# A change to a kernel

A Trainium2 kernel in Tile. Each change is traced through the code before it is run; then its result is given, and at the end why.

## The inputs

From the reference program:

~~~python
D_MODEL = 1024
BATCH = 1
SEQ = 512
DEPTH = 1
HEAD_DIM = 64
N_DIFF_HEADS = (D_MODEL // 2) // (2 * HEAD_DIM)
N_DIL_HEADS = (D_MODEL // 2) // HEAD_DIM
DIFF_WIDTH = N_DIFF_HEADS * 2 * HEAD_DIM
DIL_WIDTH = N_DIL_HEADS * HEAD_DIM
MIX_WIDTH = DIFF_WIDTH + DIL_WIDTH
D_FF = 256 * ((8 * D_MODEL // 3 + 255) // 256)
DILATED_CONFIGS = ((128, 1), (512, 4), (2048, 16))
NUM_BUCKETS = 32
MAX_DISTANCE = 2048
N_BIAS_COLS = 2 * N_DIFF_HEADS + N_DIL_HEADS
Q_BLOCK = 128
EPS = 1e-6
kernel_name = 'hybrid_diffattn_dilated_macaron'
_drawn_inputs = setup_inputs
def setup_inputs(seed: int = 0) -> dict:
    key = jax.random.key(seed)
    ks = jax.random.split(key, 20)
    f32 = jnp.float32
    nrm = lambda k, shape, scale: jax.random.normal(k, shape, f32) * scale
    gain = lambda k, shape: 1.0 + 0.05 * jax.random.normal(k, shape, f32)
    return {
        'x': jax.random.normal(ks[0], (BATCH, SEQ, D_MODEL), f32),
        'ffn1_norm': gain(ks[1], (DEPTH, D_MODEL)),
        'ffn1_w_gate': nrm(ks[2], (DEPTH, D_MODEL, D_FF), D_MODEL ** -0.5),
        'ffn1_w_up': nrm(ks[3], (DEPTH, D_MODEL, D_FF), D_MODEL ** -0.5),
        'ffn1_w_down': nrm(ks[4], (DEPTH, D_FF, D_MODEL), D_FF ** -0.5),
        'mix_norm': gain(ks[5], (DEPTH, D_MODEL)),
        'w_in': nrm(ks[6], (DEPTH, D_MODEL, 3 * MIX_WIDTH), D_MODEL ** -0.5),
        'lambda_q1': nrm(ks[7], (DEPTH, HEAD_DIM), 0.1),
        'lambda_k1': nrm(ks[8], (DEPTH, HEAD_DIM), 0.1),
        'lambda_q2': nrm(ks[9], (DEPTH, HEAD_DIM), 0.1),
        'lambda_k2': nrm(ks[10], (DEPTH, HEAD_DIM), 0.1),
        'subln_gain': gain(ks[11], (DEPTH, 2 * HEAD_DIM)),
        'w_out': nrm(ks[12], (DEPTH, MIX_WIDTH, D_MODEL), MIX_WIDTH ** -0.5),
        'ffn2_norm': gain(ks[13], (DEPTH, D_MODEL)),
        'ffn2_w_gate': nrm(ks[14], (DEPTH, D_MODEL, D_FF), D_MODEL ** -0.5),
        'ffn2_w_up': nrm(ks[15], (DEPTH, D_MODEL, D_FF), D_MODEL ** -0.5),
        'ffn2_w_down': nrm(ks[16], (DEPTH, D_FF, D_MODEL), D_FF ** -0.5),
        'rel_bias': nrm(ks[17], (NUM_BUCKETS, N_BIAS_COLS), 0.3),
        'final_norm': gain(ks[18], (D_MODEL,)),
    }
def setup_inputs(seed=0):
    import zlib
    import numpy as np
    out = dict(_drawn_inputs(seed))
    spreads = {}
    factors = {'lambda_k1': 25.056,
     'lambda_q2': 27.944,
     'lambda_k2': 42.028,
     'ffn2_norm': 3.125,
     'lambda_q1': 8.0,
     'mix_norm': 3.91}
    for name, (base, spread) in spreads.items():
        noise = np.random.default_rng([zlib.crc32(name.encode()), seed]).standard_normal(out[name].shape)
        drawn = base * np.exp(spread * noise) if base else spread * noise
        out[name] = __import__('jax').numpy.asarray(drawn.astype(out[name].dtype))
    for name, factor in factors.items():
        out[name] = (out[name] * factor).astype(out[name].dtype)
    return out
~~~

## The kernel

This version passes the check below. Parts that the changes do not touch are left out, as marked.

~~~python
# ... lines 1 to 3 stand in the diff
import concourse.bacc as _bacc
import concourse.bass as bass
import concourse.tile as _tile
from concourse import mybir
from concourse._compat import with_exitstack
from concourse.bass_utils import run_bass_kernel_spmd as _run
from concourse.masks import make_identity
F32 = mybir.dt.float32
F32R = mybir.dt.float32r
# ... lines 13 to 16 left out
P = 128
S = 512
D = 1024
FF = 2816
KD = D // P
JF = FF // P
HD = 64
NQ = S // P
EPS = 1e-6
LAM0 = 0.8 - 0.6 * math.exp(-0.3 * 0)
NB = 32
MAXD = 2048
RL = 640
BIG = 1.0e30
LAM_MAX = 1.0e30
WARM = 7
# ... lines 33 to 53 stand in the diff
    def slot(i, nm, dt=F32):
        return sl.tile([P, S], dt, tag=f"slot{i}", name=nm)
    def mm_bank(nm):
        return pp.tile([P, S], F32, tag="mm", name=nm, bufs=4)
    cp.tile([P, 96], F32, tag="pad", name="pad")
    xh = [cp.tile([P, S], F32R, tag=f"xh{k}", name=f"xh{k}") for k in range(KD)]
    xl = [cp.tile([P, S], F32R, tag=f"xl{k}", name=f"xl{k}") for k in range(KD)]
    sq = cp.tile([P, S], F32, tag="sq", name="sq")
    ones_m = cp.tile([P, P], F32, tag="ones", name="ones_m")
    ident = cp.tile([P, P], F32, tag="ident", name="ident")
    x = [None] + [cp.tile([P, S], F32, tag=f"x{k}", name=f"x{k}")[:] for k in range(1, KD)]
# ... lines 65 to 81 stand in the diff
        T.matmul(po, wh, mh, start=first, stop=False, skip_group_check=on)
        T.matmul(po, wh, ml, start=False, stop=False, skip_group_check=on)
        T.matmul(po, wl, mh, start=False, stop=last, skip_group_check=on)
    def gain(norm, k):
        return sm[:, norm * KD + k:norm * KD + k + 1]
    def split_x(k, norm, h, l, both=False):
        g = gain(norm, k)
        if both:
            A.activation(h[:, :256], x[k][:, :256], AF.Copy, scale=g)
            V.tensor_scalar_mul(h[:, 256:], x[k][:, 256:], g)
        else:
            A.activation(h[:], x[k], AF.Copy, scale=g)
        V.scalar_tensor_tensor(l[:], x[k], g, h[:].bitcast(F32), op0=ALU.mult, op1=ALU.subtract)
# ... lines 95 to 97 left out
    def square_x(k):
        if k == 0:
            A.activation(sq[:], x[k], AF.Square)
        else:
            t = tp.tile([P, S], F32, tag="ob", name=f"sqt{k}")
            A.activation(t[:], x[k], AF.Square)
            G.tensor_tensor(sq[:], sq[:], t[:], op=ALU.add)
# ... lines 105 to 121 left out
    def rstd(nm, res):
        def means():
            ps = pp.tile([P, S], F32, tag="s", name=f"st_{nm}", bufs=2)
            for i in range(NQ):
                T.matmul(ps[:, i:i + 1], sq[:, i * P:(i + 1) * P], ones_d[:, 0:1],
                         start=True, stop=True)
            v = sp.tile([P, NQ], F32, tag="nv", name=f"nv_{nm}")
            V.tensor_scalar_add(v[:], ps[:, :NQ], EPS)
            y = rsqrt_small(v[:], NQ, nm)
            col = res["col"] = sp.tile([P, NQ], F32, tag="rcol", name=f"rcol_{nm}")
            V.tensor_copy(col[:], y)
            dg = res["dg"] = tp.tile([P, S], F32, tag="ptb", name=f"dg_{nm}")
            for i in range(NQ):
                V.tensor_scalar_mul(dg[:, i * P:(i + 1) * P], ident[:], col[:, i:i + 1])
        def spread():
            pb = pp.tile([P, S], F32, tag="s", name=f"bc_{nm}", bufs=2)
            T.matmul(pb[:], ones_m[:], res["dg"][:], start=True, stop=True)
# ... lines 139 to 145 stand in the diff
        def activated(j, t):
            h = ah[j] = slot(j, f"ah{nm}{j}", F32R)
            l = al[j] = slot(JF + j, f"al{nm}{j}", F32R)
            A.copy(h[:], t[:])
            V.tensor_tensor(l[:], t[:], h[:].bitcast(F32), op=ALU.subtract)
        def gate(j, pg, pu):
            t1 = tp.tile([P, S], F32, tag="ptb", name=f"t1{nm}{j}")
            if j < n0:
                bc = res["bc"]
                V.tensor_tensor(t1[:], pg[:], bc[:], op=ALU.mult)
                A.activation(t1[:], t1[:], AF.Silu)
                t2 = tp.tile([P, S], F32, tag="ob", name=f"t2{nm}{j}")
# ... lines 158 to 163 left out
        def normed_x(p):
            for k in (2 * p, 2 * p + 1):
                n = slot(8 + k, f"nx{nm}{k}")
                nx.append(n)
                V.scalar_tensor_tensor(n[:], x[k], gain(norm, k), res["bc"][:],
                                       op0=ALU.mult, op1=ALU.mult)
# ... lines 170 to 176 stand in the diff
            tl.extend(t[:, :4 * HS] for t in rows)
            th.extend(more[:, 4 * p * HS:4 * (p + 1) * HS] for p in range(3))
            th.append([t[:, 4 * HS:] for t in rows])
        def normed_t(p):
            if p == 0:
# ... lines 182 to 191 stand in the diff
                    A.copy(th[p][:, c], t[:])
                    V.tensor_tensor(tl[p][:, c], t[:], th[p][:, c].bitcast(F32), op=ALU.subtract)
                else:
                    for q, u in enumerate((u0, u1)):
                        h = th[p][2 * i + q]
# ... lines 197 to 283 stand in the diff
            else:
                pg = mm_bank(f"pg{nm}{j}")
                pu = mm_bank(f"pu{nm}{j}")
            for hf in range(2):
                wh, wl = get_w(wgu[j, hf], f"gu{nm}{j}_{hf}")
                for kk in range(4):
                    k = hf * 4 + kk
                    for c, pt in ((0, pg), (1, pu)):
                        o = kk * 256 + c * P
                        mm3(pt[:], wh[:, o:o + P], wl[:, o:o + P], mv[0][k][:], mv[1][k][:],
                            k == 0, k == KD - 1)
                    if (j, k) in hooks:
# ... lines 296 to 326 stand in the diff
    one = sp.tile([P, 1], F32, tag="one", name="one", bufs=1)
    A.copy(one[:], ones_d[:])
    warm = pp.tile([P, S], F32, tag="s", name="warm", bufs=2)
    for i in range(WARM):
# ... lines 331 to 333 left out
    early = early_x("a")
    def add_square(k):
        V.tensor_tensor(sq[:], sq[:], sqts[k][:], op=ALU.add)
# ... lines 337 to 344 stand in the diff
                    nc.sync.dma_start(x0[:], xs)
                else:
                    nc.sync.dma_start(x[k], xT[(k - 1) * P:k * P, :])
# ... lines 348 to 360 left out
                for j in range(2):
                    for c in range(2):
                        o = kk * 512 + (2 * j + c) * P
                        mm3(heads[j][c][:], h[:, o:o + P], l[:, o:o + P],
                            early[0][k][:], early[1][k][:], k == 0, k == KD - 1)
        add_square(KD - 1)
# ... lines 367 to 379 stand in the diff
            T.matmul(pb[:16, :320], rb[:], oh[:, c0:c0 + 320], start=True, stop=True)
            V.tensor_tensor(bv[:, c0:c0 + 320], ac[:, c0:c0 + 320], pb[:16, :320],
                            op=ALU.subtract)
        nc.gpsimd.dma_start(dt_[:], bv)
# ... lines 384 to 386 left out
        nc.sync.dma_start(b[:], bass.AP(tensor=ap.tensor, offset=ap.offset,
                                        ap=[[1, P], [1, S]]))
        return b
# ... lines 390 to 399 stand in the diff
    V.tensor_tensor(lp, lt[:, 0:2, :], lt[:, 2:4, :], op=ALU.mult)
    ls = sp.tile([P, 2], F32, tag="lme", name="ls", bufs=1)
    V.reduce_sum(ls[:], lp, axis=AX.X)
# ... lines 403 to 423 left out
    at = {}
    def put(t, rank, f, *a):
        at.setdefault(t, []).append((rank, f, a))
    units, chunks = [], []
    held = {}
# ... lines 429 to 432 left out
    def load(n):
        if n < len(units) and n not in loaded:
            loaded[n] = load_w(*units[n])
            ready[n] = loaded[n][1:]
    def high(n, c):
        raw, h, l = loaded[n]
        A.copy(h[:, c:c + 512], raw[:, c:c + 512])
    def low(n, c):
        raw, h, l = loaded[n]
        V.tensor_tensor(l[:, c:c + 512], raw[:, c:c + 512], h[:, c:c + 512].bitcast(F32),
                        op=ALU.subtract)
    def prep(n, now=False):
# ... lines 445 to 460 left out
        st = {}
# ... lines 462 to 487 left out
        st = {}
# ... lines 489 to 548 left out
        st = {}
# ... lines 550 to 587 left out
            ptb = tp.tile([P, S], F32, tag="ptb", name=f"ptb{u}{m}{i}", bufs=2)
# ... lines 589 to 600 left out
            ob_ = tp.tile([P, S], F32, tag="ob", name=f"ob{u}")
# ... lines 602 to 614 left out
        def scale(a=0, b=NQ):
# ... lines 616 to 680 left out
        wh, wl = ready[wo_units[m]]
# ... lines 682 to 694 left out
    means, spread = rstd("n2", held)
# ... lines 696 to 702 left out
    with tc.manual_schedule(engines={mybir.EngineType.PE, mybir.EngineType.DVE,
                                     mybir.EngineType.Activation}):
# ... lines 705 to 728 left out
    early = early_x("b")
# ... lines 730 to 734 left out
    for m in range(WO, KD):
        if m > WO:
            prep(wo_units[m], True)
# ... lines 738 to 815 stand in the diff
    n = np.maximum(n, 0)
    ex = NB // 2
    nf = np.maximum(n, 1).astype(np.float32)
# ... lines 819 to 822 left out
def _shape_constants():
# ... lines 824 to 826 left out
    onehot = ((np.arange(NB)[:, None] == b[None, :]) & ok[None, :]).astype(np.float32)
    mult = ((d <= 128) * 1 + (d % 4 == 0) * 1 + (d % 16 == 0) * 1) * ok
    addc = np.zeros((16, RL), np.float32)
# ... lines 830 to 832 left out
def kernel(x, ffn1_norm, ffn1_w_gate, ffn1_w_up, ffn1_w_down, mix_norm, w_in,
# ... lines 834 to 836 left out
    def pair_tiles(l, r):
        n = l.shape[1] // P
        t = np.stack([a(l).reshape(2, 4, P, n, P), a(r).reshape(2, 4, P, n, P)], axis=0)
        return np.ascontiguousarray(t.transpose(4, 1, 3, 2, 0, 5)).reshape(n, 2, P, 1024)
    def col_tiles(w):
        k = w.shape[0] // P
# ... lines 843 to 852 stand in the diff
                              .transpose(0, 4, 1, 3, 2, 5)).reshape(4, 2, P, 1024)
    gcol = lambda g: a(g).reshape(KD, P).T
    smalls = np.concatenate([gcol(ffn1_norm), gcol(mix_norm), gcol(ffn2_norm), gcol(final_norm),
                             a(subln_gain).reshape(P, 1)], axis=1)
    lams = np.concatenate([a(lambda_q1), a(lambda_q2), a(lambda_k1), a(lambda_k2)], axis=1)
    xT = a(x[0]).T
    onehot, addc = _shape_constants()
    wgu1 = pair_tiles(a(ffn1_w_gate[0]), a(ffn1_w_up[0]))
    wf = wgu1[:2].reshape(2, 2, P, 2, 2, 256).transpose(1, 3, 2, 4, 0, 5).reshape(4, P, 1024)
    arrays = {
        "xs": np.ascontiguousarray(np.concatenate([xT[:P], smalls], axis=1)),
        "xT": np.ascontiguousarray(xT[P:]),
# ... lines 865 to 877 stand in the diff
        "addc": addc,
    }
    nc = _bacc.Bacc("TRN2", target_bir_lowering=False, num_devices=1,
                    dynamic_dma_scratch_size=4096)
    args = [nc.dram_tensor(n + "_dram", arrays[n].shape, mybir.dt.from_np(arrays[n].dtype),
                           kind="ExternalInput").ap() for n in _INS]
    args.append(nc.dram_tensor("out_0_dram", _OUT_SHAPE, F32, kind="ExternalOutput").ap())
# ... lines 885 to 888 left out
~~~

## The check

Each version is built for the chip and then run in the instruction-level simulator with its race detector on. The run must end, and the outputs must be finite and agree with the reference within bounds. A version can fail by a data race, a semaphore race, a deadlock, NaN or inf, wrong values, a read of memory that it has not written, or a refusal by the build. The simulator fills memory that was never written with NaN and refuses most reads of bytes that still belong to an earlier tile. Tile gives a tile its slot at its first write; tiles of one tag take their slots in the order in which the code first writes them, while other ready work may be reordered; a deadlock over slots is found when the kernel is built. The race detector takes semaphore waits and drains, with what follows from them, as order. Queue order serves between TensorE's matmuls and transposes, except in the row-tile case below; on another engine it does not order a compute instruction's write after an earlier compute instruction's read, whatever the distance. It also counts as data races, when nothing orders them, two engines on one PSUM bank and 32-partition quadrant, reads included; two matmuls from different row tiles of one tiling mode into one bank and quadrant; and two Pool instructions in which different Q7 cores both read or both write the same 16 partitions, the cores being counted from each operand's start partition. A wait on an engine's compute instruction covers its earlier compute instructions. Most reads of SBUF or PSUM bytes last written under another tensor's name are refused, padding included.

## Change 1, to the kernel above

~~~diff
--- before.py
+++ after.py
@@ -1,3 +1,4 @@
+import heapq
 import math
 from contextlib import ExitStack
 import numpy as np
@@ -33,21 +34,30 @@
 DIRECT = (0, 7)
 EARLY = (5, 3)
 PAIRED = (6, 4)
+PLAIN = 6
+SEVEN = (("a11", "w", "b11"), ("s3", "z", "t3"), ("s2", "x", "t2"), ("a12", "w", "b21"),
+         ("s1", "y", "t1"), ("a22", "x", "t4"), ("s4", "y", "b22"))
+LAST_SEVEN = SEVEN[:4] + (SEVEN[5], SEVEN[4], SEVEN[6])
+PAIR_SLOTS = ((6, 7, 16, 17, 18, 19, 20), (28, 29, 30, 31, 32, 33, 21),
+              (34, 35, 36, 37, 38, 39, 40), (41, 42, 12, 13, 43, 14, 15))
+GROUP_SUMS = (((8, 9), (10, 11), (8, 9), (10, 11)), ((8, 9), (10, 11), (0, 1), (2, 3)))
+STEP, PLAIN_STEP = 1410, 4080
 HS = S // 2
+ODD = 8
 F32_MAX = 3.4028234e38
 PSUM = bass.MemoryType.PSUM
 DRAM = bass.MemoryType.DRAM
 OFF = [0, 128, 384, 768]
 @with_exitstack
-def tile_macaron(ctx: ExitStack, tc, xs, xT, wf, wgu1, wst1, wd1, wqk, wv, wo, wgu2, wst2, wd2,
-                 lams, relb, onehot, addc, out):
+def tile_macaron(ctx: ExitStack, tc, xs, xT, wf, wgu1, wst1, wd1, wdg1, wqk, wv, wo, wgu2, wst2, wd2,
+                 wdg2, lams, relb, onehot, addc, out):
     nc = tc.nc
     V, A, G, T = nc.vector, nc.scalar, nc.gpsimd, nc.tensor
     ctx.enter_context(tc.manual_schedule(engines={mybir.EngineType.PE}))
     cp = ctx.enter_context(tc.tile_pool(name="cp", bufs=1))
     sl = ctx.enter_context(tc.tile_pool(name="sl", bufs=1))
+    tp = ctx.enter_context(tc.tile_pool(name="tp", bufs=2))
     wp = ctx.enter_context(tc.tile_pool(name="wp", bufs=3))
-    tp = ctx.enter_context(tc.tile_pool(name="tp", bufs=2))
     sp = ctx.enter_context(tc.tile_pool(name="sp", bufs=4))
     pp = ctx.enter_context(tc.tile_pool(name="pp", bufs=4, space=PSUM))
     dp = ctx.enter_context(tc.tile_pool(name="dp", bufs=1, space=DRAM))
@@ -65,17 +75,21 @@
     x0 = sp.tile([P, S + 4 * KD + 1], F32, tag="x0", name="x0", bufs=1)
     sm = x0[:, S:]
     x[0] = x0[:, :S]
-    def load_w(src, nm, n=1024):
+    w_all = wp.tile([P, 6 * 1024 + ODD], F32R, tag="w", name="w", bufs=1)
+    w_used = [0]
+    def w_place(shift=0):
+        o = w_used[0] % 3 * 1024 + shift
+        w_used[0] += 1
+        return w_all[:, o:o + 1024], w_all[:, 3072 + o:4096 + o]
+    def load_w(src, nm, n=1024, shift=0):
         raw = wp.tile([P, 1024], F32, tag="raw", name=f"raw_{nm}")
         nc.sync.dma_start(raw[:, :n], src)
-        h = wp.tile([P, 1024], F32R, tag="wh", name=f"wh_{nm}")
-        l = wp.tile([P, 1024], F32R, tag="wl", name=f"wl_{nm}")
-        return raw, h, l
+        return (raw, *w_place(shift))
     def split_w(raw, h, l, a, b):
         A.copy(h[:, a:b], raw[:, a:b])
         V.tensor_tensor(l[:, a:b], raw[:, a:b], h[:, a:b].bitcast(F32), op=ALU.subtract)
-    def get_w(src, nm, n=1024):
-        raw, h, l = load_w(src, nm, n)
+    def get_w(src, nm, n=1024, shift=0):
+        raw, h, l = load_w(src, nm, n, shift)
         split_w(raw, h, l, 0, n)
         return h, l
     def mm3(po, wh, wl, mh, ml, first, last, on=False):
@@ -139,7 +153,8 @@
             bc = res["bc"] = cp.tile([P, S], F32, tag="rbc", name=f"rbc_{nm}")
             V.tensor_copy(bc[:], pb[:])
         return means, spread
-    def ffn(wgu, wst, wd, n0, n1, norm, early, res, nm, hooks, first=None, last_halves=None):
+    def ffn(wgu, wst, wd, wdg, n0, n1, norm, early, res, nm, hooks, ended, first=None,
+            bias=None, last=None):
         eh, el = early
         ah, al, due = [None] * JF, [None] * JF, []
         nx, th, tl = [], [], []
@@ -170,7 +185,6 @@
                 A.copy(xh[k][:], n[:])
                 V.tensor_tensor(xl[k][:], n[:], xh[k][:].bitcast(F32), op=ALU.subtract)
         def t_places():
-            tp.tile([P, 8], F32, tag="odd", name=f"odd{nm}", bufs=1)
             rows = [tp.tile([P, 5 * HS], F32R, tag=f"pr{p % 2}", name=f"tt{nm}{p}")
                     for p in range(4)]
             more = tp.tile([P, 12 * HS], F32R, tag="tx", name=f"tx{nm}", bufs=1)
@@ -182,10 +196,12 @@
                 t_places()
             t0, t1 = nx[2 * p], nx[2 * p + 1]
             u0, u1 = slice(0, HS), slice(HS, S)
-            V.tensor_tensor(t0[:, u0], t0[:, u1], t0[:, u0], op=ALU.subtract)
+            V.tensor_tensor(t0[:, u0], t0[:, u0], t0[:, u1], op=ALU.subtract)
             V.tensor_tensor(t0[:, u1], t1[:, u1], t0[:, u1], op=ALU.subtract)
-            V.tensor_tensor(t1[:, u1], t1[:, u1], t0[:, u0], op=ALU.subtract)
-            V.tensor_tensor(t1[:, u0], t1[:, u0], t1[:, u1], op=ALU.subtract)
+            V.scalar_tensor_tensor(t1[:, u1], t1[:, u1], -1.0, t0[:, u0],
+                                   op0=ALU.mult, op1=ALU.subtract)
+            V.scalar_tensor_tensor(t1[:, u0], t1[:, u1], -1.0, t1[:, u0],
+                                   op0=ALU.mult, op1=ALU.subtract)
             for i, t in enumerate((t0, t1)):
                 c = slice(i * S, (i + 1) * S)
                 if p < 3:
@@ -197,87 +213,324 @@
                         A.copy(h, t[:, u])
                         V.tensor_tensor(tl[p][:, i * S + q * HS:i * S + (q + 1) * HS], t[:, u],
                                         h.bitcast(F32), op=ALU.subtract)
-        def block(k, half):
-            c = slice(half * HS, (half + 1) * HS)
-            return xh[k][:, c], xl[k][:, c]
-        def pair(j):
-            src = [wst[j + i - n1] for i in range(2)]
-            ups = [up(j + i, src[i][1]) for i in range(2)] if j == n1 else []
-            (r0, h0, l0), (r1, h1, l1) = [load_w(src[i][0], f"sg{nm}{j + i}") for i in range(2)]
-            u0, u1 = slice(0, 512), slice(512, 1024)
-            h2, l2, h3, l3 = [wp.tile([P, 1024], F32R, tag=t, name=f"{t}_{i}{nm}{j}")
-                              for i in (2, 3) for t in ("wh", "wl")]
-            s1 = tp.tile([P, S], F32, tag="ob", name=f"s1{nm}{j}")
-            s2 = tp.tile([P, S], F32, tag="ob", name=f"s2{nm}{j}")
-            def split(t, h, l):
-                A.copy(h, t)
-                V.tensor_tensor(l, t, h.bitcast(F32), op=ALU.subtract)
-                return h, l
-            a11 = split(r0[:, u0], h0[:, u0], l0[:, u0])
-            V.tensor_tensor(s1[:], r1[:, u0], r1[:, u1], op=ALU.add)
-            V.tensor_tensor(s2[:], s1[:], r0[:, u0], op=ALU.subtract)
-            w2 = split(s2[:], h0[:, u1], l0[:, u1])
-            w1 = split(s1[:], h1[:, u0], l1[:, u0])
-            V.tensor_tensor(r1[:, u0], r0[:, u0], r1[:, u0], op=ALU.subtract)
-            w3 = split(r1[:, u0], h1[:, u1], l1[:, u1])
-            a12 = split(r0[:, u1], h2[:, u0], l2[:, u0])
-            V.tensor_tensor(s2[:], r0[:, u1], s2[:], op=ALU.subtract)
-            a22 = split(r1[:, u1], h2[:, u1], l2[:, u1])
-            w4 = split(s2[:], h3[:, u0], l3[:, u0])
-            pa, pb, pc, pd = [mm_bank(f"p{c}{nm}{j}")[:, :HS] for c in "wxyz"]
-            def product(po, w, mv, first, last):
-                for p in range(4):
-                    o = slice(p * P, (p + 1) * P)
-                    mm3(po, w[0][:, o], w[1][:, o], *mv(p), first and p == 0, last and p == 3, not first)
-            def b(i, half):
-                return lambda p: block(2 * p + i, half)
-            def t(i):
-                c = slice(i * HS, (i + 1) * HS)
-                return lambda p: (th[p][i] if p == 3 else th[p][:, c], tl[p][:, c])
-            g0 = tp.tile([P, S], F32, tag="ptb", name=f"g0{nm}{j}")
-            g1 = tp.tile([P, S], F32, tag="ptb", name=f"g1{nm}{j}")
-            w = sq[:, :HS] if (j // 2) % 2 else sq[:, HS:]
-            left, right = slice(0, HS), slice(HS, S)
-            product(pa, a11, b(0, 0), True, True)
-            A.copy(w, pa)
-            product(pb, w2, t(3), True, True)
-            V.tensor_tensor(w, pb, w, op=ALU.add)
-            product(pc, w1, t(0), True, True)
-            product(pd, w3, t(1), True, True)
-            V.tensor_tensor(g1[:, right], pd, w, op=ALU.add)
-            V.tensor_tensor(g1[:, right], pc, g1[:, right], op=ALU.add)
-            product(pa, a12, b(1, 0), False, True)
-            A.activation(g0[:, left], pa, AF.Silu)
-            product(pd, a22, t(2), False, True)
-            V.tensor_tensor(g1[:, left], pd, w, op=ALU.add)
-            A.activation(g1[:], g1[:], AF.Silu)
-            product(pc, w4, b(1, 1), False, True)
-            V.tensor_tensor(g0[:, right], pc, w, op=ALU.add)
-            A.activation(g0[:, right], g0[:, right], AF.Silu)
-            for i, g in enumerate((g0, g1)):
-                pu = ups[i] if ups else up(j + i, src[i][1])
-                V.tensor_tensor(g[:], pu[:], g[:], op=ALU.mult)
-                activated(j + i, g)
-        def up(j, src):
-            wh, wl = get_w(src, f"su{nm}{j}")
-            pu = pp.tile([P, S], F32, tag="t", name=f"pu{nm}{j}", bufs=2)
+        def up(j):
+            wh, wl = up_w[j]
+            pu = ups[j] = pp.tile([P, S], F32, tag="t", name=f"pu{nm}{j}", bufs=2)
             for k in range(KD):
-                o = slice(k * P, (k + 1) * P)
+                o = k // 2 * P + k % 2 * 4 * P
+                o = slice(o, o + P)
                 mm3(pu[:], wh[:, o], wl[:, o], xh[k][:], xl[k][:], k == 0, k == KD - 1)
-                prepared(j, k)
-            return pu
+                yield k
+        def up_weights(j):
+            up_w[j] = get_w(wst[j - n1][1], f"su{nm}{j}")
+        ups, up_w = {}, {}
+        left, right = slice(0, HS), slice(HS, S)
+        units = [("g", n1)]
+        for j in range(n1 + 2, PLAIN + 8, 2):
+            units += [("g", j), ("u", j)]
+        units += [("p", m) for m in range(5)] + [("d", 0, m) for m in range(0, KD, 2)]
+        for j in range(PLAIN + 8, JF, 2):
+            units += [("g", j), ("u", j)]
+        units += [("p", m) for m in range(5, KD)] + [("d", 1, m) for m in range(0, KD, 2)]
+        ops, begin, starts, now = [], {}, [], 0
+        for u in units:
+            begin[u] = len(ops)
+            seven = LAST_SEVEN if last is not None and u == units[-1] else SEVEN
+            for o in (("p",),) if u[0] == "p" else seven:
+                ops.append((u, o))
+                starts.append(now)
+                now += PLAIN_STEP if u[0] == "p" else STEP
+        starts.append(now)
+        def rows(u):
+            if u[0] == "d":
+                return wdg[u[1], u[2]], wdg[u[1], u[2] + 1]
+            return [wst[u[1] + i - n1][int(u[0] == "u")] for i in range(2)]
+        def sum_slots(u):
+            if u[0] == "d":
+                return GROUP_SUMS[u[1]][u[2] // 2]
+            if u == units[0]:
+                return PAIR_SLOTS[0][:2]
+            if u[1] == PLAIN + 8:
+                return GROUP_SUMS[0][u[0] == "u"]
+            o = 2 if u[0] == "g" else 4
+            return PAIR_SLOTS[(u[1] - PLAIN) // 2 % 4][o:o + 2]
+        sums, raws, second, made, half, g, hs = {}, {}, {}, {}, [], {}, {}
+        def weight_sums(u):
+            r0, r1 = rows(u)
+            a11, a21, a22 = r0[:, :512], r1[:, :512], r1[:, 512:]
+            sums[u] = []
+            for i, (a, b) in enumerate(((a21, a22), (a11, a21))):
+                t = slot(sum_slots(u)[i], f"s{2 * i + 1}{nm}{'_'.join(map(str, u))}")
+                nc.sync.dma_start(t[:], a)
+                nc.gpsimd.dma_start(t[:], b, accum_op=ALU.add)
+                sums[u].append(t)
+        def load(u):
+            raws[u] = []
+            whole = [wd[u[1]]] if u[0] == "p" else [rows(u)[0], rows(u)[1][:, 512:]]
+            for a in whole:
+                t = wp.tile([P, 1024], F32, tag="raw", name=f"raw{len(raws[u])}{nm}{u[0]}")
+                nc.sync.dma_start(t[:, :a.shape[-1]], a)
+                raws[u].append(t)
+        def source(t):
+            u, o = ops[t]
+            r0 = raws[u][0]
+            if o[0] == "p":
+                return r0[:, :PLAIN * P]
+            return {"a11": r0[:, :512], "a12": r0[:, 512:], "a22": raws[u][-1][:, :512],
+                    "s1": sums[u][0][:], "s3": sums[u][1][:], "s2": second.get(u),
+                    "s4": second.get(u)}[o[0]]
+        def total(t):
+            u, o = ops[t]
+            r0 = raws[u][0]
+            if o[0] == "s2":
+                s2 = second[u] = tp.tile([P, S], F32, tag="ob", name=f"s2{nm}{t}")[:]
+                V.tensor_tensor(s2, sums[u][0][:], r0[:, :512], op=ALU.add)
+            else:
+                V.tensor_tensor(second[u], r0[:, 512:], second[u], op=ALU.add)
+        def high(t):
+            u, o = ops[t]
+            if o[0] == "p":
+                half.clear()
+                h, l = w_place()
+                made[t] = h[:, :PLAIN * P], l[:, :PLAIN * P]
+            else:
+                if not half:
+                    h, l = w_place(ODD)
+                    half.extend([(h[:, :512], l[:, :512]), (h[:, 512:], l[:, 512:])])
+                    if t and ops[t - 1][1][0] == "p":
+                        half.pop(0)
+                made[t] = half.pop(0)
+            A.copy(made[t][0], source(t))
+        def low(t):
+            h, l = made[t]
+            V.tensor_tensor(l, source(t), h.bitcast(F32), op=ALU.subtract)
+        def moving(u, block):
+            if u[0] == "d":
+                return [hs[PLAIN + 8 * u[1] + 2 * p][block] for p in range(4)]
+            if block[0] == "b":
+                k, c = int(block[1]) - 1, (left, right)[int(block[2]) - 1]
+                return [(xh[2 * p + k][:, c], xl[2 * p + k][:, c]) for p in range(4)]
+            i = ("t1", "t3", "t4", "t2").index(block)
+            c = slice(i * HS, (i + 1) * HS)
+            return [(th[p][i] if p == 3 else th[p][:, c], tl[p][:, c]) for p in range(4)]
+        events, count = [], [0]
+        def at(time, rank, f, *a):
+            count[0] += 1
+            heapq.heappush(events, (time, rank, count[0], f, a))
+        def put(time, f, *a):
+            at(time, 0, f, *a)
+        def run(until):
+            while events and events[0][0] <= until:
+                _, _, _, f, a = heapq.heappop(events)
+                f(*a)
+        def add(o, a, b):
+            V.tensor_tensor(o, a, b, op=ALU.add)
+        def mul(o, a, b):
+            V.tensor_tensor(o, a, b, op=ALU.mult)
+        def less(o, a, b):
+            V.tensor_tensor(o, a, b, op=ALU.subtract)
+        def stt(o, a, f, b, op1):
+            V.scalar_tensor_tensor(o, a, f, b, op0=ALU.mult, op1=op1)
+        def product(t):
+            u, o = ops[t]
+            h, l = made.pop(t)
+            if o[0] == "p":
+                m = u[1]
+                po = mm_bank(f"pd{nm}{m}")
+                for k in range(PLAIN):
+                    c = slice(k * P, (k + 1) * P)
+                    mm3(po[:], h[:, c], l[:, c], ah[k][:], al[k][:], k == 0, k == PLAIN - 1)
+                put(starts[t + 1], stt, x[m], po[:], 0.5, x[m], ALU.add)
+                return
+            if t == begin[u]:
+                made[u] = {}
+                for b, tag in zip("wxyz", bank_tags(u)):
+                    made[u][b] = pp.tile([P, S], F32, tag=tag, name=f"p{b}{u[0]}{nm}{t}",
+                                         bufs=4 if tag == "mm" else 2)[:, :HS]
+            banks = made[u]
+            seeded = o[0] not in ("a11", "s3")
+            for p, mv in enumerate(moving(u, o[2])):
+                c = slice(p * P, (p + 1) * P)
+                mm3(banks[o[1]], h[:, c], l[:, c], *mv, not seeded and p == 0, p == 3, seeded)
+            if o[0] == "a11":
+                put(starts[t + 1], A.copy, banks["x"], banks["w"])
+            elif o[0] == "s2":
+                put(starts[t + 1], A.copy, banks["y"], banks["x"])
+            elif u[0] == "d":
+                down_step(starts[t + 1], u, o[0], banks)
+            else:
+                pair_step(starts[t + 1], u, o[0], banks)
+        def bank_tags(u):
+            seq = [v for v in units if v[0] != "p"]
+            n = seq.index(u)
+            return ("mm",) * 4 if n == 0 or n % 2 else ("s", "t", "t", "s")
+        def pair_step(t, u, o, banks):
+            j = u[1]
+            pw, px, py, pz = (banks[b] for b in "wxyz")
+            p7 = (sq if u[0] == "u" else res["bc"])[:, left]
+            if o == "s3":
+                put(t, A.copy, p7, pz)
+            elif u[0] == "g":
+                if o == "a12":
+                    def first_block():
+                        g[j] = [tp.tile([P, S], F32, tag="ptb", name=f"g{r}{nm}{j}")
+                                for r in range(2)]
+                        A.activation(g[j][0][:, left], pw, AF.Silu)
+                    put(t, first_block)
+                    if j == n1:
+                        put(t + STEP, lambda: mul(g[j][0][:, left], ups[j][:, left],
+                                                  g[j][0][:, left]))
+                    return
+                if o == "s2":
+                    return
+                g0, g1 = g[j]
+                if o == "s1":
+                    put(t, add, g1[:, right], py, p7)
+                elif o == "a22":
+                    put(t, add, g1[:, left], px, p7)
+                    put(t + STEP * (j > n1),
+                        lambda: A.activation(g1[:], g1[:], AF.Silu, scale=-1.0))
+                elif o == "s4":
+                    put(t, A.activation, g0[:, right], py, AF.Silu)
+                    if j == n1:
+                        put(t, mul, g1[:], ups[j + 1][:], g1[:])
+                        put(t + STEP, mul, g0[:, right], ups[j][:, right], g0[:, right])
+                        kept(j, t, t - 2 * STEP, t + STEP)
+            else:
+                g0, g1 = g[j]
+                if o == "a12":
+                    put(t, mul, g0[:, left], pw, g0[:, left])
+                elif o == "s1":
+                    put(t, add, sq[:, right], py, p7)
+                elif o == "a22":
+                    put(t, add, sq[:, left], px, p7)
+                    put(t, stt, g1[:], sq[:], -1.0, g1[:], ALU.mult)
+                elif o == "s4":
+                    put(t, mul, g0[:, right], py, g0[:, right])
+                    kept(j, t - STEP, t - 3 * STEP, t)
+        def kept(j, t1, t0, t2):
+            g0, g1 = g[j]
+            def cast(o, a):
+                A.copy(o, a)
+            def rest(o, a, h):
+                V.tensor_tensor(o, a, h.bitcast(F32), op=ALU.subtract)
+            def parts(t, h, l, a):
+                put(t, cast, h, a)
+                put(t + STEP, rest, l, a, h)
+            if j < PLAIN:
+                for r, t in ((1, t1), (0, t2)):
+                    h = ah[j + r] = slot(j + r, f"ah{nm}{j + r}", F32R)
+                    l = al[j + r] = slot(JF + j + r, f"al{nm}{j + r}", F32R)
+                    parts(t + STEP, h[:], l[:], g[j][r][:])
+                return
+            places = [lambda n=n, i=i: slot(i, f"h{n}{nm}{j}", F32R)
+                      for n, i in enumerate(PAIR_SLOTS[(j - PLAIN) // 2 % 4])]
+            t = {}
+            def b11():
+                t["b"] = places[0]()
+                A.copy(t["b"][:, left], g0[:, left])
+            def b2():
+                t["h2"] = places[1]()
+                A.copy(t["h2"][:], g1[:])
+            def b2_rest():
+                t["l2"] = places[2]()
+                rest(t["l2"][:], g1[:], t["h2"][:])
+            def t0_parts():
+                t["h0"] = places[3]()
+                A.copy(t["h0"][:], g0[:])
+            def t0_rest():
+                t["l0"] = places[4]()
+                rest(t["l0"][:], g0[:], t["h0"][:])
+            def t1_parts():
+                t["h1"] = places[5]()
+                A.copy(t["h1"][:], g1[:])
+            def t1_rest():
+                t["l1"] = places[6]()
+                rest(t["l1"][:], g1[:], t["h1"][:])
+                b = hs[j] = {"b11": (t["b"][:, left], t["b"][:, right])}
+                for n, i, c in (("b21", 2, left), ("b22", 2, right), ("t1", 0, left),
+                                ("t3", 0, right), ("t4", 1, left), ("t2", 1, right)):
+                    b[n] = t[f"h{i}"][:, c], t[f"l{i}"][:, c]
+            put(t0 + STEP, b11)
+            put(t0 + 2 * STEP, lambda: rest(t["b"][:, right], g0[:, left], t["b"][:, left]))
+            put(t1 + STEP, b2)
+            n = max(t1, t2) + STEP
+            put(n, b2_rest)
+            put(n, less, g0[:, left], g0[:, left], g0[:, right])
+            put(n, less, g0[:, right], g1[:, right], g0[:, right])
+            put(n + STEP, t0_parts)
+            put(n + STEP, stt, g1[:, right], g1[:, right], -1.0, g0[:, left], ALU.subtract)
+            put(n + STEP, stt, g1[:, left], g1[:, right], -1.0, g1[:, left], ALU.subtract)
+            put(n + STEP, t1_parts)
+            put(n + 2 * STEP, t0_rest)
+            put(n + 2 * STEP, t1_rest)
+        def down_step(t, u, o, banks):
+            _, group, m = u
+            pw, px, py, pz = (banks[b] for b in "wxyz")
+            p7 = res["bc"][:, left]
+            x0_, x1_ = x[m], x[m + 1]
+            if o == "s3":
+                put(t, A.copy, p7, pz)
+                for c in (left, right):
+                    put(t + STEP, stt, x1_[:, c], p7, -0.5, x1_[:, c], ALU.add)
+            elif o == "a12":
+                put(t, stt, x0_[:, left], pw, 0.5, x0_[:, left], ALU.add)
+            elif o == "s1":
+                put(t, stt, x1_[:, right], py, -0.5, x1_[:, right], ALU.add)
+            elif o == "a22":
+                put(t, stt, x1_[:, left], px, -0.5, x1_[:, left], ALU.add)
+            else:
+                put(t, stt, x0_[:, right], py, 0.5, x0_[:, right], ALU.add)
+            if last is not None and u == units[-1]:
+                last(t, o, put)
+            elif group == 1 and o in ("a22", "s4"):
+                ended(m + (o == "a22"), t, put)
+        def pipeline():
+            seen = {}
+            for t, (u, o) in enumerate(ops):
+                if o[0] == "p":
+                    at(starts[t] - 2 * PLAIN_STEP, 1, load, u)
+                    at(starts[t] - 2 * STEP, 3, high, t)
+                    at(starts[t] - STEP, 2.5, low, t)
+                else:
+                    if t == begin[u]:
+                        if u != units[0]:
+                            time, s0 = starts[t] - 14 * STEP, sum_slots(u)
+                            if s0 in seen:
+                                time = max(time, starts[begin[seen[s0]] + 2])
+                            seen[s0] = u
+                            at(time, 1, weight_sums, u)
+                        at(starts[t] - 7 * STEP, 1.5, load, u)
+                    if o[0] in ("s2", "s4"):
+                        at(starts[t] - 5 * STEP, 2, total, t)
+                    at(starts[t] - 4 * STEP, 3, high, t)
+                    at(starts[t] - 3 * STEP, 2.5, low, t)
+                at(starts[t], 4, product, t)
+            if bias is not None:
+                at(starts[begin["p", 5]], 5, bias[0])
+                at(starts[begin["d", 1, 0] + 2], 5, bias[1])
+            up_weights(n1 + 1)
+            for i in range(2):
+                for k in up(n1 + i):
+                    prepared(n1 + i, k)
+                    run((8 * i + k - 15) * 680)
+            run(1 << 40)
         j0 = 0
         if first is not None:
             j0 = 2
             due += first
         prepare = {(n0 - 2 + p // 2, 1 + p % 2 * 4): (normed_x, p) for p in range(4)}
         prepare.update({(n0, 3): (normed_t, 0), (n0, 7): (normed_t, 1),
-                        (n0 + 1, 3): (normed_t, 2), (n0 + 2, 3): (normed_t, 3)})
+                        (n0 + 1, 3): (normed_t, 2), (n0 + 2, 0): (normed_t, 3)})
         def prepared(j, k):
             if (j, k) in prepare:
                 f, p = prepare[j, k]
                 f(p)
+        order = ExitStack()
         for j in range(j0, n1):
+            if j == n0:
+                order.enter_context(tc.manual_schedule(engines={mybir.EngineType.SP,
+                                                                mybir.EngineType.Pool}))
             mv = (eh, el) if j < n0 else (xh, xl)
             if j == 2 and first is not None:
                 pg, pu = [pp.tile([P, S], F32, tag="t", name=f"p{c}{nm}2", bufs=2) for c in "gu"]
@@ -296,31 +549,16 @@
                         hooks[j, k]()
                         while due and "bc" in res:
                             gate(*due.pop(0))
+                    if (j, k) == (n1 - 1, 5):
+                        up_weights(n1)
                     prepared(j, k)
+                    if (j, k) == (n0, 0):
+                        weight_sums(units[0])
             due.append((j, pg, pu))
             while due and "bc" in res:
                 gate(*due.pop(0))
-        for j in range(n1, JF, 2):
-            pair(j)
-        for m in range(KD):
-            if m == 1 and "down" in hooks:
-                hooks["down"]()
-            if m == KD - 1 and last_halves is not None:
-                parts = [get_w(wd[m, :, c0 * P:min(JF, c0 + 8) * P], f"d{nm}{m}_{c0}",
-                               min(8, JF - c0) * P) for c0 in range(0, JF, 8)]
-                last_halves(parts, ah, al)
-                break
-            po = mm_bank(f"pd{nm}{m}")
-            for c0 in range(0, JF, 8):
-                n = min(8, JF - c0)
-                wh, wl = get_w(wd[m, :, c0 * P:(c0 + n) * P], f"d{nm}{m}_{c0}", n * P)
-                for kk in range(n):
-                    k = c0 + kk
-                    o = kk * P
-                    mm3(po[:], wh[:, o:o + P], wl[:, o:o + P], ah[k][:], al[k][:],
-                        k == 0, k == JF - 1)
-            V.scalar_tensor_tensor(x[m], po[:], 0.5, x[m], op0=ALU.mult, op1=ALU.add)
-            yield m
+        with order, tc.manual_schedule(engines={mybir.EngineType.DVE, mybir.EngineType.Activation}):
+            pipeline()
     G.memset(ones_m[:], 1.0)
     ones_d = sp.tile([P, 1], F32, tag="onesd", name="ones_d", bufs=1)
     G.memset(ones_d[:], 1.0 / D)
@@ -337,8 +575,7 @@
     with tc.manual_schedule(engines={mybir.EngineType.DVE, mybir.EngineType.Activation}):
         for t in range(4):
             raw = wp.tile([P, 1024], F32, tag="raw", name=f"raw_f{t}")
-            h = wp.tile([P, 1024], F32R, tag="wh", name=f"wh_f{t}")
-            l = wp.tile([P, 1024], F32R, tag="wl", name=f"wl_f{t}")
+            h, l = w_place()
             for kk in range(2):
                 k = 2 * t + kk
                 if k == 0:
@@ -367,13 +604,17 @@
     firsts = [(j, *heads[j]) for j in range(2)]
     make_identity(nc, ident)
     dt_ = dp.tile([16, RL], F32, name="bias_rows")
-    def bias_rows():
+    bias_in = []
+    def bias_load():
         oh = tp.tile([P, 1280], F32, tag="pr0", name="oh")[:NB, :RL]
         nc.gpsimd.dma_start(oh, onehot)
         rb = sp.tile([NB, 16], F32, tag="rb", name="rb", bufs=1)
         nc.gpsimd.dma_start(rb[:], relb)
         ac = tp.tile([P, 1280], F32, tag="pr1", name="ac")[:16, :RL]
         nc.gpsimd.dma_start(ac, addc)
+        bias_in.extend([oh, rb, ac])
+    def bias_rows():
+        oh, rb, ac = bias_in
         bv = tp.tile([P, 1280], F32, tag="pr0", name="bv")[:16, :RL]
         for c0 in (0, 320):
             pb = pp.tile([P, S], F32, tag="s", name=f"pbias{c0}", bufs=2)
@@ -390,10 +631,24 @@
     n1 = {}
     means, spread = rstd("n1", n1)
     means()
-    for m in ffn(wgu1, wst1, wd1, EARLY[0], PAIRED[0], 0, early, n1, "a",
-                 {(2, 2): spread, "down": bias_rows}, firsts):
-        split_x(m, 1, xh[m], xl[m])
-        square_x(m)
+    def squared(m, t, put):
+        if m == 1:
+            put(t + STEP, A.activation, sq[:], x[m], AF.Square)
+            return
+        sqt = {}
+        def square():
+            sqt[0] = tp.tile([P, S], F32, tag="ptb", name=f"sqd{m}")
+            A.activation(sqt[0][:], x[m], AF.Square)
+        put(t + STEP, square)
+        put(t + 2 * STEP, lambda: V.tensor_tensor(sq[:], sq[:], sqt[0][:], op=ALU.add))
+    def to_mixer(m, t, put):
+        g = gain(1, m)
+        put(t + STEP, lambda: A.activation(xh[m][:], x[m], AF.Copy, scale=g))
+        squared(m, t, put)
+        put(t + 2 * STEP, lambda: V.scalar_tensor_tensor(xl[m][:], x[m], g, xh[m][:].bitcast(F32),
+                                                  op0=ALU.mult, op1=ALU.subtract))
+    ffn(wgu1, wst1, wd1, wdg1, EARLY[0], PAIRED[0], 0, early, n1, "a", {(2, 2): spread}, to_mixer,
+        firsts, (bias_load, bias_rows))
     lt = tp.tile([P, S], F32, tag="ob", name="lt")[:, :4 * HD].rearrange("p (a d) -> p a d", a=4)
     nc.gpsimd.dma_start(lt.rearrange("p a d -> p (a d)"), lams.to_broadcast([P, 4 * HD]))
     lp = tp.tile([P, S], F32, tag="ob", name="lp")[:, :2 * HD].rearrange("p (a d) -> p a d", a=2)
@@ -738,78 +993,72 @@
         wo_ps[m] = mm_bank(f"pwo{m}")
         wo_mm(m, range(KD))
         wo_end(m)
-    m7 = KD - 1
     eps = sp.tile([P, 1], F32, tag="eps", name="eps", bufs=1)
     G.memset(eps[:], EPS)
-    def last_halves(parts, ah, al):
-        st = {}
-        def products(hh, ks):
-            if ks[0] == 0:
-                st["po", hh] = mm_bank(f"pdl{hh}")
-            c = slice(hh * HS, (hh + 1) * HS)
-            for k in ks:
-                wh, wl = parts[k // 8]
-                o = (k % 8) * P
-                mm3(st["po", hh][:, :HS], wh[:, o:o + P], wl[:, o:o + P], ah[k][:, c], al[k][:, c],
-                    k == 0, k == JF - 1)
-        def update(hh):
-            c = slice(hh * HS, (hh + 1) * HS)
-            V.scalar_tensor_tensor(x[m7][:, c], st["po", hh][:, :HS], 0.5, x[m7][:, c],
-                                   op0=ALU.mult, op1=ALU.add)
-            t = st["sq", hh] = tp.tile([P, S], F32, tag="ob", name=f"sql{hh}")
-            A.activation(t[:, :HS], x[m7][:, c], AF.Square)
-        def means(hh):
-            ps = pp.tile([P, S], F32, tag="s", name=f"st_n4{hh}", bufs=2)
-            n = NQ // 2
-            for i in range(n):
-                c = slice((hh * n + i) * P, (hh * n + i + 1) * P)
-                T.matmul(ps[:, i:i + 1], sq[:, c], ones_d[:, 0:1], start=True, stop=False)
-                T.matmul(ps[:, i:i + 1], st["sq", hh][:, i * P:(i + 1) * P], ones_d[:, 0:1],
-                         start=False, stop=True)
-            y = sp.tile([P, n], F32, tag="ly", name=f"ly{hh}")
-            t = sp.tile([P, n], F32, tag="lt", name=f"lt{hh}")
-            A.activation(y[:], ps[:, :n], AF.Sqrt, bias=eps[:])
-            V.reciprocal(y[:], y[:])
-            V.scalar_tensor_tensor(t[:], y[:], -0.5, y[:], op0=ALU.mult, op1=ALU.mult)
-            V.scalar_tensor_tensor(t[:], ps[:, :n], EPS, t[:], op0=ALU.add, op1=ALU.mult)
-            V.scalar_tensor_tensor(y[:], t[:], 1.5, y[:], op0=ALU.add, op1=ALU.mult)
-            dg = st["dg", hh] = tp.tile([P, S], F32, tag="ptb", name=f"dgl{hh}")
-            for i in range(n):
-                V.tensor_scalar_mul(dg[:, i * P:(i + 1) * P], ident[:], y[:, i:i + 1])
-        def spread(hh):
-            pb = pp.tile([P, S], F32, tag="t", name=f"bcl{hh}", bufs=2)
-            T.matmul(pb[:, :HS], ones_m[:], st["dg", hh][:, :HS], start=True, stop=True)
-            c = slice(hh * HS, (hh + 1) * HS)
-            for g2 in range(KD // 2):
-                y = cp.tile([P, S], F32, tag=f"xh{hh * 4 + g2}", name=f"y{hh}{g2}")
-                y2 = y[:].rearrange("p (m q) -> p m q", m=2)
-                for j in range(2):
-                    m = 2 * g2 + j
-                    V.scalar_tensor_tensor(y2[:, j, :], x[m][:, c], sm[:, 3 * KD + m:3 * KD + m + 1],
-                                           pb[:, :HS], op0=ALU.mult, op1=ALU.mult)
-                    if hh == 1 and g2 == KD // 2 - 1:
-                        nc.sync.dma_start(out[m * P:(m + 1) * P, c], y2[:, j, :])
-                if hh == 0 or g2 < KD // 2 - 1:
-                    nc.sync.dma_start(
-                        out[2 * g2 * P:(2 * g2 + 2) * P, c].rearrange("(m p) q -> p m q", p=P), y2)
-        root = sp.tile([P, 1], F32, tag="root", name="root", bufs=1)
-        A.activation(root[:], sq[:, :1], AF.Sqrt)
-        products(0, range(JF))
-        update(0)
-        products(1, range(0, 5))
-        means(0)
-        products(1, range(5, 11))
-        spread(0)
-        products(1, range(11, JF))
-        update(1)
-        means(1)
-        spread(1)
+    root = sp.tile([P, 1], F32, tag="root", name="root", bufs=1)
+    fin = {}
+    def last(t, o, put):
+        left, right = slice(0, HS), slice(HS, S)
+        if o == "s3":
+            fin["sq"] = [slot(4 + i, f"sql{i}") for i in range(2)]
+        q6, q7 = fin["sq"]
+        for name, n, q, c in (("a12", KD - 2, q6, left), ("a22", KD - 1, q7, left),
+                              ("s1", KD - 1, q7, right), ("s4", KD - 2, q6, right)):
+            if o == name:
+                put(t, A.activation, q[:, c], x[n][:, c], AF.Square)
+        if o == "s3":
+            put(t, A.activation, root[:], eps[:], AF.Sqrt)
+        elif o == "s1":
+            put(t, final_means, 0)
+        elif o == "s4":
+            put(t, final_end)
+    def final_means(hh):
+        ps = pp.tile([P, S], F32, tag="mm", name=f"st_n4{hh}", bufs=4)
+        n = NQ // 2
+        for i in range(n):
+            c = slice((hh * n + i) * P, (hh * n + i + 1) * P)
+            for q, src in enumerate((sq, *fin["sq"])):
+                T.matmul(ps[:, i:i + 1], src[:, c], ones_d[:, 0:1], start=q == 0, stop=q == 2)
+        y = sp.tile([P, n], F32, tag="ly", name=f"ly{hh}")
+        t = sp.tile([P, n], F32, tag="lt", name=f"lt{hh}")
+        A.activation(y[:], ps[:, :n], AF.Sqrt, bias=eps[:])
+        V.reciprocal(y[:], y[:])
+        V.scalar_tensor_tensor(t[:], y[:], -0.5, y[:], op0=ALU.mult, op1=ALU.mult)
+        V.scalar_tensor_tensor(t[:], ps[:, :n], EPS, t[:], op0=ALU.add, op1=ALU.mult)
+        V.scalar_tensor_tensor(y[:], t[:], 1.5, y[:], op0=ALU.add, op1=ALU.mult)
+        dg = fin["dg", hh] = tp.tile([P, S], F32, tag="ptb", name=f"dgl{hh}")
+        for i in range(n):
+            V.tensor_scalar_mul(dg[:, i * P:(i + 1) * P], ident[:], y[:, i:i + 1])
+    def final_spread(hh):
+        pb = fin["pb", hh] = pp.tile([P, S], F32, tag="mm", name=f"bcl{hh}", bufs=4)
+        T.matmul(pb[:, :HS], ones_m[:], fin["dg", hh][:, :HS], start=True, stop=True)
+    def final_out(hh, pairs):
+        c = slice(hh * HS, (hh + 1) * HS)
+        pb = fin["pb", hh]
+        for g2 in pairs:
+            y = cp.tile([P, S], F32, tag=f"xh{hh * 4 + g2}", name=f"y{hh}{g2}")
+            y2 = y[:].rearrange("p (m q) -> p m q", m=2)
+            for j in range(2):
+                m = 2 * g2 + j
+                V.scalar_tensor_tensor(y2[:, j, :], x[m][:, c], sm[:, 3 * KD + m:3 * KD + m + 1],
+                                       pb[:, :HS], op0=ALU.mult, op1=ALU.mult)
+                if hh == 1 and g2 == KD // 2 - 1:
+                    nc.sync.dma_start(out[m * P:(m + 1) * P, c], y2[:, j, :])
+            if hh == 0 or g2 < KD // 2 - 1:
+                nc.sync.dma_start(
+                    out[2 * g2 * P:(2 * g2 + 2) * P, c].rearrange("(m p) q -> p m q", p=P), y2)
+    def final_end():
+        final_spread(0)
+        final_out(0, range(1))
+        final_means(1)
+        final_out(0, range(1, 4))
+        final_spread(1)
+        final_out(1, range(4))
     n3 = {}
     means, spread = rstd("n3", n3)
-    for m in ffn(wgu2, wst2, wd2, EARLY[1], PAIRED[1], 2, early, n3, "b",
-                 {(0, 4): means, (0, 7): spread}, last_halves=last_halves):
-        square_x(m)
-_INS = ["xs", "xT", "wf", "wgu1", "wst1", "wd1", "wqk", "wv", "wo", "wgu2", "wst2", "wd2",
+    ffn(wgu2, wst2, wd2, wdg2, EARLY[1], PAIRED[1], 2, early, n3, "b",
+        {(0, 4): means, (0, 7): spread}, squared, last=last)
+_INS = ["xs", "xT", "wf", "wgu1", "wst1", "wd1", "wdg1", "wqk", "wv", "wo", "wgu2", "wst2", "wd2", "wdg2",
         "lams", "relb", "onehot", "addc"]
 _OUT_SHAPE = [D, S]
 def _bucket(n):
@@ -843,10 +1092,14 @@
         n = w.shape[1] // P
         return np.ascontiguousarray(a(w).reshape(k, P, n, P).transpose(2, 1, 0, 3)).reshape(n, P, k * P)
     def block_tiles(g, u, n):
-        g, u = [col_tiles(t)[n:].reshape(JF - n, P, KD, P) for t in (g, u)]
-        g = np.concatenate([g[:, :, 0::2], g[:, :, 1::2]], axis=2)
-        return np.ascontiguousarray(np.stack([g, u], axis=1)).reshape(JF - n, 2, P, KD * P)
+        t = np.stack([col_tiles(w)[n:].reshape(JF - n, P, KD, P) for w in (g, u)], axis=1)
+        t = np.concatenate([t[:, :, :, 0::2], t[:, :, :, 1::2]], axis=3)
+        return np.ascontiguousarray(t).reshape(JF - n, 2, P, KD * P)
+    def group_tiles(w):
+        t = w[:, :, PLAIN * P:].reshape(KD, P, 2, 4, 2, P)
+        return np.ascontiguousarray(t.transpose(2, 0, 1, 4, 3, 5)).reshape(2, KD, P, 8 * P)
     wi = a(w_in[0])
+    wd1, wd2 = col_tiles(a(ffn1_w_down[0])), col_tiles(a(ffn2_w_down[0]))
     qa, ka, va, qb, kb, vb = [wi[:, i * 512:(i + 1) * 512] for i in range(6)]
     wqk = pair_tiles(np.concatenate([qa, qb], 1), np.concatenate([ka, kb], 1))
     wv = np.ascontiguousarray(np.stack([va, vb]).reshape(2, 2, 4, P, 2, 256)
@@ -865,13 +1118,15 @@
         "wf": np.ascontiguousarray(wf),
         "wgu1": np.ascontiguousarray(wgu1[:PAIRED[0]]),
         "wst1": block_tiles(ffn1_w_gate[0], ffn1_w_up[0], PAIRED[0]),
-        "wd1": col_tiles(a(ffn1_w_down[0])),
+        "wd1": np.ascontiguousarray(wd1[:, :, :PLAIN * P]),
+        "wdg1": group_tiles(wd1),
         "wqk": wqk,
         "wv": wv,
         "wo": col_tiles(a(w_out[0])),
         "wgu2": np.ascontiguousarray(pair_tiles(a(ffn2_w_gate[0]), a(ffn2_w_up[0]))[:PAIRED[1]]),
         "wst2": block_tiles(ffn2_w_gate[0], ffn2_w_up[0], PAIRED[1]),
-        "wd2": col_tiles(a(ffn2_w_down[0])),
+        "wd2": np.ascontiguousarray(wd2[:, :, :PLAIN * P]),
+        "wdg2": group_tiles(wd2),
         "lams": np.ascontiguousarray(lams),
         "relb": a(rel_bias),
         "onehot": onehot,
~~~

### Trace

1. Hunks, in order.
- Constants: `PLAIN`, `SEVEN`, `LAST_SEVEN`, `PAIR_SLOTS`, `GROUP_SUMS`, `ODD`.
- Weights: tags `wh`/`wl` become one tile `w_all` cut by `w_place`; pad `odd` goes.
- `normed_t`: changed signs.
- `pair`, `up` and the down loop become an event heap over units g, u, p and d. This touches slots 0..43 and tags ptb, ob, raw, mm, s, t, `sq` and `res["bc"]`.
- SP and Pool are scheduled manually from `j == n0`.
- Bias work is split into load and rows; `to_mixer`/`squared` replace the yield loop.
- The final norm is rebuilt on mm banks.
- Host: `wdg`, shortened `wd`, and `block_tiles` reordered for the up weights too.

2. Space. `w_all` is (6144+8)*4 = 24608 bytes against 2*3*4096 = 24576. The 32-byte growth is offset by the removed `odd` tile [P,8]. The slots still number 44. PSUM is mm 4 + s 2 + t 2 = 8 banks.

3. Signs. The sums are `(a21, a22), (a11, a21)`, both added. Does this lose Winograd's subtraction? Take rows [A11 A12; -A21 -A22]. Then S3 = a11+a21, S1 = -(a21+a22), S2 = -(s1+a11) and S4 = a12+s2. The moving side now has t0 left = B11-B12 = -T1, t0 right = B22-B12 = T3, t1 right = -B22-(B11-B12) = -T2, and t1 left = T2-B21 = T4. Hence s1·t1 = P5, s2·t2 = P6, and a22·t4 = -P4, which is added as required. The second row comes out negated. `scale=-1.0`, `stt(g1[:], sq[:], -1.0, ...)` and the factors -0.5 undo it.

4. Layout. `block_tiles` puts even k first; `up` reads `k // 2 * P + k % 2 * 4 * P`, so k=0→0, k=1→512, k=7→896, all correct. `group_tiles` transposes to (group, m, partition, i, p, col), so a11 is i=0 with p=0..3. `hs[PLAIN + 8 * u[1] + 2 * p]` gives j=6,8,10,12 and 14,16,18,20, all written by `kept`. For PAIRED=4, j=4 takes the `j < PLAIN` branch and fills ah[4], ah[5].

5. PSUM seeding. `A.copy` of w into x precedes matmuls with start=False. The PSUM page of the Trainium skill says an engine write does not set the bits, so x must already hold set bits in columns 0:256. Tags by unit: unit 0 and odd units use mm; even units use ("s","t","t","s"). So x and y never take an s bank, in one of which `means` of `rstd` leaves only a single column set. The t banks last held `ups`, 512 columns on 128 partitions. The mm banks held pg/pu or pd at full width, or a seven-product bank at 256 columns, which start on w/z sets and x/y keep. The seeds are therefore added to. The full rotation of mm slots through the mixer lies partly in omitted lines.

6. Reads against later adds in y. s1's readers are put at starts[t+1] with rank 0; s4's product has rank 4 and is later still. With LAST_SEVEN, s4 comes directly after s1, and rank 0 still precedes rank 4. x is copied to y at begin+3; y is first accumulated at begin+4 (begin+5 in the last unit). w is copied before a12.

7. Shifted weight places. A shifted place k covers k*1024+8 to k*1024+1032, spilling 8 columns into the next. Does that destroy live columns?
- Up to shifted: a11's high at -5640 is popped by run(-5440), after k=7 of `up(n1)`. s3's second half then spills on a dead place. a12 at -1410 pops after k=5 of `up(n1+1)`, and the columns hit belong to its k=0.
- Shifted to p: p's high lies 2 STEP ahead, while s4 has yet to run. Seven-ops before p0 number 49 (PAIRED 6) or 63; both odd, so s4 sits in the first half and the overwritten tail is empty. After the p units, `half.pop(0)` starts in the second half: 28+56 = 84 ops leave 83 after the first, again odd.
- p to d: placed at -5640, the spill hits p3's place, whose product was at -8160. The next spill, at -2820, hits p4's, whose product was at -4080.
- Middle trip: a pair's place is rewritten at starts[t]-4 STEP over ops t-6 and t-5, already emitted. The last l ends at 3072+2056+1024 = 6152, in bounds.

8. Without separate tiles, overwrite safety rests on program order. The plain loops call `get_w` directly before use, and `up_weights` at (n1-1,5) leaves hf=1 in the previous place. The mixer's `load(n)` picks a place early; that at most three units are live there is in omitted lines.

9. Slots. Are sums dead before reuse? d0 m=4 reuses (8,9) at max(start-14 STEP, begin(d0,0)+2). s1's low is at begin+1 and s3's earlier, so reads come first. g14 waits likewise on d0 m=4, u14 on d0 m=6. g16 loads slots 30,31 at g14's begin, after the last d0 product. d1 m=4 takes 0,1 at d1's begin, after p7. sql takes 4,5, also past p7. In `kept`, places 2..5 reuse its own g and u sums after their lows.

10. raw has three buffers; each seven unit takes two, 7 STEP ahead. The second tile waits for r0, last read by s4's total at begin+1. SP can stall there, but Vector and Activation need nothing issued behind that DMA by then, since sums run 14 STEP ahead. No cycle closes. ptb: g[j]'s last rests are at t+3 STEP, and the next `first_block` is at t+4. For j=n1 of ffn a both fall at t+4, but the rests were pushed earlier and have the lower count.

11. `g0, g1 = g[j]` at s1's product: `first_block` has the same time with rank 0, so g[j] exists. The events of `b11` lie in the past when pushed but still pop before `rest`. g0 left is differenced only at n, after both; g1 changes only at n+STEP, after `b2_rest`.

12. Accumulating DMA: issued from gpsimd, as the DMA page requires for accumulate. The first DMA and the accumulate name one tile, so the dependency gives the completion wait that page asks for.

13. Norms. `ended(m+1)` at a22 precedes `ended(m)` at s4, so m=1 initializes `sq` whole. x[1] then has both halves and P7. xh[m] is rewritten after all g/u products. Bias tiles in pr0/pr1 come after u20's last product; their s banks are free, as d1 m=0 has index 19 (or 21), mm. The last unit has index 22 or 24, so it uses s/t and leaves mm to `st_n4` and `bcl`. `final_means(0)` at s1 needs left halves only, written by a12 and a22; `sq` got m=4 at two steps into the unit.

14. Weighing. No printed line breaks. The riskiest new access is p's unshifted write beside the shifted place that s4 still needs, closed by the odd op count and `half.pop(0)`. What remains uncertain is the mixer's use of `w_place` and the bit state of mm banks after omitted code. The forecast is that the version passes.

Verdict before the run: it passes the check (chance of passing: 73 in 100).

### Result

The version passed the check. It also gave the right result on a Trainium2 chip.

## Why change 1 passed

A near version deadlocked:

~~~text
DeadlockException: Deadlock detected!
Tile raw1ag_1080 (needed by I-1081, InstDMACopy from kernel.py::272) is waiting for a slot of tag 'raw' of pool 'wp' (bufs=3); all of that tag's slots are held by raw0ag_1078, raw0au_932, raw1au_934.
Tile g1a8_1016 (needed by I-1038, InstTensorTensor from kernel.py::327) is waiting for a slot of tag 'ptb' of pool 'tp' (bufs=2); all of that tag's slots are held by g0a8_1015, g1a6_876.
If the tiles on a line above must be live at the same time, raise bufs= for their tag or give some of them another tag.
  line 1136, in kernel: with _tile.TileContext(nc) as tc:
~~~

From that version to this one:

~~~diff
--- before.py
+++ after.py
@@ -378,4 +378,7 @@
                         A.activation(g[j][0][:, left], pw, AF.Silu)
                     put(t, first_block)
+                    if j == n1:
+                        put(t + STEP, lambda: mul(g[j][0][:, left], ups[j][:, left],
+                                                  g[j][0][:, left]))
                     return
                 if o == "s2":
@@ -386,11 +389,12 @@
                 elif o == "a22":
                     put(t, add, g1[:, left], px, p7)
-                    put(t + STEP, lambda: A.activation(g1[:], g1[:], AF.Silu, scale=-1.0))
+                    put(t + STEP * (j > n1),
+                        lambda: A.activation(g1[:], g1[:], AF.Silu, scale=-1.0))
                 elif o == "s4":
                     put(t, A.activation, g0[:, right], py, AF.Silu)
                     if j == n1:
-                        for r in (1, 0):
-                            put(t + (2 - r) * STEP, mul, g[j][r][:], ups[j + r][:], g[j][r][:])
-                        kept(j, t + STEP, t + 2 * STEP, t + 2 * STEP)
+                        put(t, mul, g1[:], ups[j + 1][:], g1[:])
+                        put(t + STEP, mul, g0[:, right], ups[j][:, right], g0[:, right])
+                        kept(j, t, t - 2 * STEP, t + STEP)
             else:
                 g0, g1 = g[j]
@@ -458,7 +462,7 @@
             put(n + STEP, stt, g1[:, right], g1[:, right], -1.0, g0[:, left], ALU.subtract)
             put(n + STEP, stt, g1[:, left], g1[:, right], -1.0, g1[:, left], ALU.subtract)
+            put(n + STEP, t1_parts)
             put(n + 2 * STEP, t0_rest)
-            put(n + 2 * STEP, t1_parts)
-            put(n + 3 * STEP, t1_rest)
+            put(n + 2 * STEP, t1_rest)
         def down_step(t, u, o, banks):
             _, group, m = u
@@ -629,5 +633,5 @@
     means()
     def squared(m, t, put):
-        if m == 0:
+        if m == 1:
             put(t + STEP, A.activation, sq[:], x[m], AF.Square)
             return
~~~

The tightest place is the turnover of the two `ptb` buffers after the first paired unit of ffn a, j=6. Let t be the end of its `s4` and count in STEPs. The next unit writes `g0a8` at t+4, through `first_block`. It first writes `g1a8` at t+5, through `add, g1[:, right], py, p7` after `s1`.

In the near version `kept(j, t + STEP, t + 2 * STEP, t + 2 * STEP)` gave n = t+3. `t1_rest`, the last reader of `g1a6`, came at n+3 = t+6. Vector is under `manual_schedule`, so the `g1a8` add stood ahead of the read that frees its slot. The message names this: `g1a8_1016`, needed by an InstTensorTensor, waits while `g0a8_1015` and `g1a6_876` hold the tag. The `raw` line is likely a follow-on, since the reads that would free those tiles sit behind the blocked add.

Here the left product moves up, Silu on `g1` runs a step earlier, and `kept(j, t, t - 2 * STEP, t + STEP)` gives n = t+2. `put(n + 2 * STEP, t1_rest)` then lands at t+4, before the add. Later pairs have n = t+1 and finish at t+3. The deciding rule, a slot given at first write and refused while all of the tag's slots are held, which deadlocks when under `manual_schedule` the reads that would free one stand behind that write, comes from the stated check, the message and the engine order.

The trace in hindsight. The forecast was right. Step 10 looked at this tag but compared only j=n1's last rests with the next `first_block`: in ffn a both fall at t+4, the rests on Vector and the write of `g0a8` on Activation. What decided it is that `g1a8` itself is first written a step later, at t+5, behind `t1_rest` in Vector's order.

Step 9 is false in "places 2..5 reuse its own g and u sums". For j=14 the sums lie in slots 8 to 11 and places 2..5 are slots 16 to 19; for j=6 of ffn a the g sums lie in 6 and 7, which are places 0 and 1. Step 10's "sums run 14 STEP ahead" is too wide: by the `max` that step 9 quotes, the sums of d0 m=4, d0 m=6, g14 and u14 run 12 STEP ahead. That is still before their loads at 7 STEP, so the conclusion stands.

The counts 49, 63, 83, 24608 and the indices 19, 21, 22, 24 recount correctly. Step 8, and part of step 5, rested on left-out mixer lines. The simulator pass settles those doubts for the simulator, and the chip run gave the right result.

To carry over. When a hand-timed event schedule replaces loops under a manual engine order, compute for each small-`bufs` tag the time of the old tile's last read and the new tile's first write. Do this above all for the first unit, whose timing differs from the rest.
